# A change to a kernel

A Trainium2 kernel in Tile for eight cores. Each change is traced through the code before it is run; then its result is given, and at the end why.

## The inputs

From the reference program:

~~~python
D_MODEL = 2048
BATCH = 1
SEQ = 256
DEPTH = 2
HEAD_DIM = 128
A_HEADS = 6
A_HALF = HEAD_DIM // 2
A_WIDTH = A_HEADS * HEAD_DIM
B_HEADS = 6
B_WIDTH = B_HEADS * HEAD_DIM
B_Q_RANK = 512
B_KV_RANK = 256
IDX_HEADS = 16
IDX_DIM = 64
TOPK_MAX = 256
C_GROUPS = 4
C_GROUP_DIM = 128
C_WIDTH = C_GROUPS * C_GROUP_DIM
CHUNK = 128
MIX_WIDTH = A_WIDTH + B_WIDTH + C_WIDTH
IN_SIZES = (A_WIDTH, A_WIDTH, A_WIDTH, B_Q_RANK, B_KV_RANK, IDX_DIM, IDX_HEADS, C_WIDTH, C_WIDTH)
IN_COLS = sum(IN_SIZES)
MEM_LEN = 256
X_HEADS = 4
X_DIM = 128
FFN_HIDDEN = ((-(-8 * D_MODEL // 3) + 255) // 256) * 256
REL_BUCKETS = 32
REL_MAX_DIST = 128
REL_HEADS = A_HEADS + B_HEADS
Q_BLOCK = 128
EPS = 1e-6
kernel_name = "hybrid_diffattn_dsa_gmlp_block"
_drawn_inputs = setup_float32
def setup_float32(seed: int = 0) -> dict:
    key = jax.random.key(0)
    ks = iter(jax.random.split(key, 40))
    f32 = jnp.float32
    def nrm(shape, scale):
        return jax.random.normal(next(ks), shape, f32) * scale
    def gain(shape):
        return 1.0 + 0.05 * jax.random.normal(next(ks), shape, f32)
    L = DEPTH
    return {
        "x": nrm((BATCH, SEQ, D_MODEL), 1.0),
        "mem": nrm((BATCH, MEM_LEN, D_MODEL), 1.0),
        "rel_bias": nrm((REL_BUCKETS, REL_HEADS), 0.5),
        "mix_pre_g": gain((L, D_MODEL)),
        "mix_post_g": gain((L, D_MODEL)),
        "w_in": nrm((L, D_MODEL, IN_COLS), D_MODEL ** -0.5),
        "w_out": nrm((L, MIX_WIDTH, D_MODEL), MIX_WIDTH ** -0.5),
        "a_lambda": nrm((L, 4, A_HALF), 0.1),
        "a_sub_g": gain((L, HEAD_DIM)),
        "b_cq_g": gain((L, B_Q_RANK)),
        "b_ckv_g": gain((L, B_KV_RANK)),
        "b_w_uq": nrm((L, B_Q_RANK, B_HEADS, HEAD_DIM), B_Q_RANK ** -0.5),
        "b_w_qidx": nrm((L, B_Q_RANK, IDX_HEADS, IDX_DIM), B_Q_RANK ** -0.5),
        "b_w_uk": nrm((L, B_KV_RANK, B_HEADS, HEAD_DIM), B_KV_RANK ** -0.5),
        "b_w_uv": nrm((L, B_KV_RANK, B_HEADS, HEAD_DIM), B_KV_RANK ** -0.5),
        "c_ln_g": gain((L, C_WIDTH)),
        "c_ln_b": nrm((L, C_WIDTH), 0.02),
        "c_w_s": nrm((L, C_GROUPS, CHUNK, CHUNK), CHUNK ** -0.5),
        "c_b_s": 1.0 + nrm((L, C_GROUPS, CHUNK), 0.1),
        "x_pre_g": gain((L, D_MODEL)),
        "x_post_g": gain((L, D_MODEL)),
        "mem_g": gain((L, D_MODEL)),
        "x_wq": nrm((L, D_MODEL, X_HEADS, X_DIM), D_MODEL ** -0.5),
        "x_wkv": nrm((L, D_MODEL, 2, X_HEADS, X_DIM), D_MODEL ** -0.5),
        "x_wo": nrm((L, X_HEADS, X_DIM, D_MODEL), (X_HEADS * X_DIM) ** -0.5),
        "f_pre_g": gain((L, D_MODEL)),
        "f_post_g": gain((L, D_MODEL)),
        "f_w_gu": nrm((L, D_MODEL, 2, FFN_HIDDEN), D_MODEL ** -0.5),
        "f_w_down": nrm((L, FFN_HIDDEN, D_MODEL), FFN_HIDDEN ** -0.5),
    }
def setup_float32(seed=0):
    import zlib
    import numpy as np
    out = dict(_drawn_inputs(seed))
    spreads = {}
    factors = {'c_ln_g': 2.936, 'c_ln_b': 6.375, 'b_ckv_g': 3.322}
    for name, (base, spread) in spreads.items():
        noise = np.random.default_rng([zlib.crc32(name.encode()), seed]).standard_normal(out[name].shape)
        drawn = base * np.exp(spread * noise) if base else spread * noise
        out[name] = __import__('jax').numpy.asarray(drawn.astype(out[name].dtype))
    for name, factor in factors.items():
        out[name] = (out[name] * factor).astype(out[name].dtype)
    return out
def setup_inputs():
    return {k: jnp.asarray(v).astype(jnp.bfloat16) for k, v in setup_float32(0).items()}
~~~

## The kernel

This version passes the check below. Parts that the changes do not touch are left out, as marked.

~~~python
import math
import numpy as np
import concourse.bass as bass
from concourse import mybir
F32 = mybir.dt.float32
F16 = mybir.dt.float16
I32 = mybir.dt.int32
BF = mybir.dt.bfloat16
ALU = mybir.AluOpType
ACTF = mybir.ActivationFunctionType
AX = mybir.AxisListType
GROUPS = [list(range(8))]
# ... lines 13 to 38 left out
def kernel(tc, ins, outs):
# ... lines 40 to 42 left out
    V, A, GP = nc.vector, nc.scalar, nc.gpsimd
# ... lines 44 to 50 left out
    for c in range(8):
# ... lines 52 to 56 left out
        for r in range(128):
            cc_np[c, r, 256 + r % 32] = 1.0
            cd_np[c, r % 32, 512 + r] = 1.0
            for hh in range(2):
                for par in range(2):
                    cc_np[c, r, 288 + hh * 8 + (r // 32) * 2 + par] = 1.0
# ... lines 63 to 72 left out
    with contextlib.ExitStack() as es:
# ... lines 74 to 78 left out
        s1 = es.enter_context(tc.sbuf_pool(name="s1", bufs=1))
        pp = es.enter_context(tc.psum_pool(name="pp", bufs=8))
        def ps(dt=F32):
            return pp.tile([128, 512 if dt == F32 else 1024], dt, tag="ps", name="ps", bufs=7)
        def pl_():
            return pp.tile([128, 512], F32, tag="pl", name="pl", bufs=1)
        def mm(o, l, r, start, stop):
            nc.tensor.matmul(o, l, r, start=start, stop=stop)
        def chain(o, terms):
            n = len(terms)
            for i, (l, r) in enumerate(terms):
                mm(o, l, r, i == 0, i == n - 1)
        def PR(P2):
            return ((0, 0), (0, 1), (1, 0)) if P2 == 2 else ((0, 0),)
# ... lines 93 to 98 left out
        identb = cst.tile([128, 128], BF, name="identb")
        V.tensor_copy(identb[:], identf[:])
# ... lines 101 to 115 left out
        def warm(rhs, n):
            p = ps()
            for _ in range(n):
                mm(p[:, 0:256], identb[:], rhs, True, True)
# ... lines 120 to 127 left out
        def load_win(l):
# ... lines 129 to 141 left out
                    ld(576, 42, pid * 42 + 2816)
            def rest(i, after, ks=(0, 8)):
                c0, off = ((0, h * 128), (128, h * 128 + 768), (384, h * 128 + 1536))[i]
                if after is not None:
                    for k0 in ks:
                        gate(w[0:1, k0, c0:c0 + 1], after)
                ld(c0, 128, off, ks)
            return w, first, rest
        def load_b1(l, after):
            qx = w2.tile([128, 4, 1024], BF, name=f"qx{l}", offset=25920)
            if after is not None:
                gate(qx[0:1, 0, 0:1], after)
            sync.dma_start(out=qx[:], in_=ins["b_w_qidx"][l].rearrange("(k p) g d -> p k (g d)", p=128))
            return qx
        def load_b2(l, after):
            uk = w2.tile([128, 2, 768], BF, name=f"uk{l}", offset=34112)
            if after is not None:
                gate(uk[0:1, 0, 0:1], after)
            sync.dma_start(out=uk[:], in_=ins["b_w_uk"][l].rearrange("(k p) h d -> p k (h d)", p=128))
            uq = w2.tile([128, 4, 768], BF, name=f"uq{l}", offset=19776)
            if after is not None:
                gate(uq[0:1, 0, 0:1], after)
            sync.dma_start(out=uq[:], in_=ins["b_w_uq"][l].rearrange("(k p) h d -> p k (h d)", p=128))
            ukT = w2.tile([128, 6, 256], BF, name=f"ukT{l}", offset=40256)
            return uq, uk, ukT
        def load_uv(l, after):
            uv = w2.tile([128, 2, 768], BF, name=f"uv{l}", offset=37184)
            if after is not None:
                gate(uv[0:1, 0, 0:1], after)
# ... lines 171 to 182 stand in the diff
                gate(w[0:1, 0, 0:1], after)
            sync.dma_start(out=w[:], in_=ins["w_out"][l].rearrange("(k p) c -> p k c", p=128))
            return w
        def load_wkv(l, after):
            w = wp.tile([128, 16, 128], BF, tag="wkv", name="wkv")
            if after is not None:
                gate(w[0:1, 0, 0:1], after)
            sync.dma_start(out=w[:], in_=ins["x_wkv"][l].rearrange("(k p) a b e -> p k (a b e)", p=128))
            return w
        def load_x(l, g0, g1, g2):
            wq = big.tile([128, 16, 512], BF, tag="xg", name="wq")
            wo = big.tile([128, 4, 2048], BF, tag="wo", name="wo")
            for k0 in (0, 4):
                gate(wq[0:1, k0, 0:1], g0)
            yield wq, wo
            for k0 in (8, 12):
                gate(wq[0:1, k0, 0:1], g1)
            yield
            for k0 in range(4):
                gate(wo[0:1, k0, 0:1], g2)
            for k0 in (0, 4, 8, 12):
                sync.dma_start(out=wq[:, k0:k0 + 4, :], in_=ins["x_wq"][l, k0 * 128:(k0 + 4) * 128].rearrange("(k p) h e -> p k (h e)", p=128))
            for k0 in range(4):
                sync.dma_start(out=wo[:, k0, :], in_=ins["x_wo"][l, k0])
        def gate(dst, src):
            GP.tensor_copy(dst, src)
        def load_f(l, after):
            gu = []
            for q in range(4):
                g = w2.tile([128, 4, 1408], BF, name=f"gu{l}_{q}", offset=q * 11264)
                gate(g[0:1, 0, 0:1], after)
                sync.dma_start(out=g[:], in_=ins["f_w_gu"][l, q * 512:(q + 1) * 512].rearrange("(k p) c f -> p k (c f)", p=128))
                gu.append(g)
# ... lines 216 to 244 left out
        def rpow_ops(out_, x, V=V):
# ... lines 246 to 251 left out
            if V is GP:
# ... lines 253 to 270 left out
        def rms_sum(src3, ones):
            K = src3.shape[1]
            p = ps()
            mm(p[:, 0:32], onesr[:], epsr[:], True, False)
# ... lines 275 to 277 left out
            for i in range(nh):
# ... lines 279 to 281 left out
                mm(p[:, 0:32], ones[:], red[:, i, :], False, i == nh - 1)
# ... lines 283 to 290 left out
        def norm_split(src3, l, gname, s16, P2, E=None):
# ... lines 292 to 294 left out
        def norm_phases(src3, l, gname, s16, P2, E=None, E2=None, RP=None):
# ... lines 296 to 299 left out
            if RP is None:
                yield rpow_ops(r[:], p[:, 0:32])
            else:
                yield
                ms_ = st.tile([128, 32], F32, tag="rms", name="ms_", bufs=1)
                A.copy(ms_[:], p[:, 0:32])
                yield rpow_ops(r[:], ms_[:], RP)
            E2 = E2 or V
            E2.tensor_tensor(out=s16[:, 0], in0=u[:], in1=bt(r, 16), op=ALU.mult)
            if P2 == 2:
                w = s1.tile([128, 16, 32], F32, tag="dx", name="u2")
                (GP if E2 is GP else E or GP).tensor_tensor(out=w[:], in0=u[:], in1=bt(r, 16), op=ALU.mult)
                E2.tensor_sub(s16[:, 1], w[:], s16[:, 0])
        class Residual:
# ... lines 314 to 318 left out
            def half(self, i, d):
# ... lines 320 to 323 left out
            def finish(self, h):
                self.p = ps()
                mm(self.p[:, 0:32], onesr[:], epsr[:], True, False)
                for i in range(2):
                    mm(self.p[:, 0:32], ones2048[:], self.red[:, i, :], False, i == 1)
# ... lines 329 to 333 left out
        def split_ps(dst, p, P2, scale=None):
            if scale is None:
                A.copy(dst(0), p)
                if P2 == 2:
                    V.tensor_sub(dst(1), p, dst(0))
            else:
                A.mul(dst(0), p, scale)
                if P2 == 2:
                    V.scalar_tensor_tensor(out=dst(1), in0=p, scalar=scale, in1=dst(0), op0=ALU.mult, op1=ALU.subtract)
        def softmax(p_ps, rows, n, e):
            m = st.tile([128, 2], F32, tag="sm_m", name="sm_m")
            V.tensor_reduce(out=m[0:rows, 0:1], in_=p_ps, axis=AX.X, op=ALU.max, negate=True)
            A.activation(e, p_ps, ACTF.Exp, bias=m[0:rows, 0:1], accum_out=m[0:rows, 1:2])
            r = st.tile([128, 1], F32, tag="sm_r", name="sm_r")
            V.reciprocal(r[0:rows, :], m[0:rows, 1:2])
            return r
        def ident_for(dt):
            return identf if dt == F32 else identh
        h = cst.tile([128, 16, 32], F32, name="h")
        memT = cst.tile([128, 16, 32], F32, name="memT")
        def to_T(src, dst):
            pt = ps(BF)
            for k in range(16):
                nc.tensor.transpose(pt[:, k * 32:(k + 1) * 32], src[:, k * 128:(k + 1) * 128], identb[0:32, 0:32])
            V.tensor_copy(dst[:], pt[:, 0:512].rearrange("p (k t) -> p k t", k=16))
        to_T(xown, h)
        pt = ps(BF)
        nc.tensor.transpose(pt[:, 0:32], g0[:], identb[0:32, 0:32])
        V.tensor_copy(G[:, 0:32], pt[:, 0:32])
# ... lines 363 to 387 left out
        lamt = s1.tile([128, 8, 64], BF, tag="at", name="lamt")
# ... lines 389 to 393 left out
        def small_prep():
            for tl, base, n in ((gB, 160, 96), (gA, 32, 126)):
                pt = ps(BF)
                nc.tensor.transpose(pt[:, 0:n], tl[0:n, :], identb[0:n, 0:n])
                V.tensor_copy(G[:, base:base + n], pt[:, 0:n])
            to_T(memown, memT)
            CT["e4"] = cc32[:, 0:256].rearrange("p (a b) -> p a b", a=2)
            CT["sel"] = cc32[:, 256:288]
            CT["hm"] = cc32[:, 288:304]
            cb = cst.tile([32, 640], BF, name="cb")
            A.copy(cb[:], cd32[:])
# ... lines 405 to 407 left out
        def bias_tables():
            ohb = s1.tile([32, 512], BF, tag="acc", name="ohb")
            GP.tensor_copy(ohb[:], ohf[:])
            pt = ps()
            mm(pt[0:6, :], rb_b[:, 6:12], ohb[:], True, True)
            tB = s1.tile([6, 512], BF, tag="work", name="tB")
            V.tensor_add(tB[:], pt[0:6, :], negt[0:6, :])
            pt = ps()
            mm(pt[0:1, :], rb_b[:, 12:13], ohb[:], True, True)
            tA = s1.tile([1, 512], BF, tag="kidT", name="tA")
            V.tensor_add(tA[:], pt[0:1, :], negt[0:1, :])
# ... lines 419 to 424 left out
        def bias_read():
            biasB = cst.tile([128, 2, 256], BF, name="biasB")
            boff = 255 - pid * 32
            for hh in range(6):
                sync.dma_start(out=biasB[(hh % 4) * 32:(hh % 4) * 32 + 32, hh // 4, :],
# ... lines 430 to 434 left out
            return biasA, biasB
        def prep_scalars():
# ... lines 437 to 443 left out
            A.activation(le[:], ls[:], ACTF.Exp)
            for l in range(2):
# ... lines 446 to 453 left out
                res.append((nlam, subg, wm))
            return res
        def prep_spatial(pre):
            wmTs = []
            for l in range(2):
                nlam, subg, wm = pre[l]
                pt = ps(BF)
                for g in range(4):
                    for hf in range(2):
                        o = (hf * 4 + g) * 32
                        nc.tensor.transpose(pt[:, o:o + 32], wm[:, g, hf, :], identb[0:32, 0:32])
                wmT = cst.tile([128, 2, 4, 32], BF, name=f"wmT{l}")
                A.copy(wmT[:].rearrange("p a g t -> p (a g t)"), pt[:, 0:256])
                wmTs.append(wmT)
            yield
            for l in range(2):
                nlam, subg, wm = pre[l]
                wmT = wmTs[l]
                pt = ps()
                for hf in range(2):
                    mm(pt[:, 0:128], ones1[:], wmT[:, hf].rearrange("p g t -> p (g t)"), hf == 0, hf == 1)
                Z = cst.tile([128, 4, 32], F32, name=f"Z{l}")
                V.tensor_tensor(out=Z[:], in0=pt[:, 0:128].rearrange("p (g t) -> p g t", g=4), in1=bg(l, "lnb"), op=ALU.mult)
# ... lines 477 to 484 left out
        def gelu_ops(dst, x, shape):
# ... lines 486 to 493 left out
            return [lambda: A.square(v1, x),
                    lambda: V.tensor_scalar(out=v1, in0=v1, scalar1=GC1, scalar2=1.0, op0=ALU.mult, op1=ALU.add),
                    lambda: V.tensor_tensor(out=v1, in0=v1, in1=x, op=ALU.mult),
                    lambda: A.activation(v2, v1, ACTF.Tanh, scale=GC0),
# ... lines 498 to 512 left out
        def mem_T(P2, kva):
            for hh in range(4):
                pt = ps(F16)
                for a in range(P2):
                    for b in range(2):
                        nc.tensor.transpose(pt[:, (a * 2 + b) * 128:(a * 2 + b + 1) * 128], kva[:, 4 + hh, a, b * 128:(b + 1) * 128], identh[:])
                A.copy(kva[:, 4 + hh, 0:P2, :].rearrange("p a m -> p (a m)"), pt[:, 0:256 * P2])
        PREP = [None, None]
        mh = None
        for l in range(2):
            P2 = 2 if l == 0 else 1
            SD = F32 if l == 0 else F16
# ... lines 525 to 553 left out
            def projp(p, c0, M, a, ks=range(16)):
                for k in ks:
                    mm(p[0:M, 0:256], win[:, k, c0:c0 + M], xg[:, a, :, k, :], a == 0 and k == 0, a == 1 and k == 15)
            if l == 0:
# ... lines 558 to 560 left out
                PRE = prep_scalars()
# ... lines 562 to 565 left out
            nT = s1.tile([128, 256], F32, tag="nT", name="nT")
            A.copy(nT[0:106, :], pn[0:106, 0:256])
            projp(pT, 256, 128, 1, range(4))
            pn2 = ps()
            for tt in range(2):
                nc.tensor.transpose(pn2[:, tt * 106:(tt + 1) * 106], nT[0:106, tt * 128:(tt + 1) * 128], identf[0:106, 0:106])
            projp(pT, 256, 128, 1, range(4, 16))
            tsend = s1.tile([128, 8, 32], F32, tag="mAs", name="tsend")
            if l == 0:
                mh, mph = mem_norm(0)
                next(mph)
                psp = prep_spatial(PRE)
# ... lines 578 to 582 left out
            A.copy(cvr[:], pn3[:, :, 0:64])
# ... lines 584 to 587 left out
            A.copy(tsend[:].rearrange("p s t -> p (s t)"), pT[:, 0:256])
            if l == 0:
                next(psp)
# ... lines 591 to 595 left out
            if l == 1:
                win_rest(0, None)
            win_rest(1, g_n)
            uq, uk, ukT = load_b2(l, g_n)
            win_rest(2, g_n)
            uv = load_uv(l, g_n)
            if l == 0:
                biasA, biasB = bias_read()
            if l == 0:
                wkv = load_wkv(l, g_n)
                wout = load_out(l, nrec[0:1, 0, 0, 0:1])
            else:
                wkv, wout = W["wkv"], W["wout"]
            AD = F32 if l == 0 else F16
            pq = ps()
            todo = {c0: [(a, k) for a in range(P2) for k in range(16)] for c0 in (0, 128, 384)}
            def fill(p_, c0, n):
                for _ in range(min(n, len(todo[c0]))):
                    a, k = todo[c0].pop(0)
                    mm(p_[:, 0:256], win[:, k, c0:c0 + 128], xg[:, a, :, k, :], a == 0 and k == 0, a == P2 - 1 and k == 15)
            fill(pq, 0, 12 if l == 0 else 16)
            V.tensor_tensor(out=cqn[:], in0=trec[:, 0:4, :], in1=bg(l, "cq"), op=ALU.mult)
            A.copy(cqs[:, 0], cqn[:])
            V.tensor_sub(cqs[:, 1], cqn[:], cqs[:, 0])
            sqq = s1.tile([128, 16, 32], F32, tag="sq", name="sqq")
            redq = st.tile([128, 2, 32], F32, tag="red", name="redq")
            A.square(sqq[:, 0:4], trec[:, 0:4, :])
            V.tensor_reduce(out=redq[:, 0, :], in_=sqq[:, 0:4].rearrange("p k t -> p t k"), axis=AX.X, op=ALU.add)
            gcu = s1.tile([128, 4, 32], F32, tag="gcu", name="gcu")
# ... lines 625 to 633 stand in the diff
            qi = s1.tile([128, 8, 32], F32, tag="qi", name="qi")
            A.copy(qi[:].rearrange("p j t -> p (j t)"), p[:, 0:256])
            kid = s1.tile([128, 2, 2, 64], F32, tag="kid", name="kid")
            V.tensor_copy(kid[:, :, :, 0:38], nrec[:, 6, :, 4:42].unsqueeze(2).broadcast_to([128, 2, 2, 38]))
            V.tensor_copy(kid[:, :, :, 38:64], nrec[:, 7, :, 0:26].unsqueeze(2).broadcast_to([128, 2, 2, 26]))
            cat = s1.tile([128, 2, 256], F32, tag="cat", name="cat")
            GP.tensor_copy(cat[:, :, 0:252].rearrange("p a (r f) -> p a r f", r=6), nrec[:, 0:6, :, 0:42].rearrange("p r a f -> p a r f"))
            GP.tensor_copy(cat[:, :, 252:256], nrec[:, 6, :, 0:4])
            if l == 0:
                for f in next(mph):
                    f()
                for _ in mph:
                    pass
            for f in gof[4:6]:
                f()
            pw = ps()
            for tt in range(2):
                mm(pw[:, 0:16], CT["e4"][:, tt, :], nrec[:, 7, tt, 26:42], tt == 0, tt == 1)
            pk2 = ps()
            for tt in range(2):
                nc.tensor.transpose(pk2[:, tt * 128:(tt + 1) * 128], kid[:, tt].rearrange("p j f -> p (j f)"), identf[:])
            wpr = s1.tile([128, 16], F32, tag="wpr", name="wpr")
            V.tensor_tensor(out=wpr[:], in0=pw[:, 0:16], in1=CT["hm"], op=ALU.mult)
            kidT = s1.tile([128, 256], F32, tag="kidT", name="kidT")
            V.tensor_copy(kidT[:], pk2[:, 0:256])
# ... lines 659 to 665 stand in the diff
            for tt in range(2):
                cj = st.tile([128, 256], F32, tag="sm_s", name="cj")
                A.activation(cj[:], cat[:, tt, :], ACTF.Square, accum_out=cs[:, tt:tt + 1])
            csum = s1.tile([128, 2], F32, tag="csum", name="csum")
            nmean = s1.tile([128, 2], F32, tag="nmean", name="nmean")
            b3 = s1.tile([128, 2], F32, tag="b3", name="b3")
            nb = s1.tile([128, 2], F32, tag="nb", name="nb")
            cval = [nrec[:, :, tt, 42:106] for tt in range(2)]
            def c_junk():
                return s1.tile([128, 8, 64], F32, tag="cvc", name="cjk")
# ... lines 676 to 689 stand in the diff
            for fs_ in zip(rpow_ops(rq[:], prq[:, 0:32]), rpow_ops(cs[:], cs[:])):
                for f in fs_:
                    f()
            rqs = st.tile([128, 32], F32, tag="rqs", name="rqs")
            V.tensor_scalar(out=rqs[:], in0=rq[:], scalar1=128 ** -0.5, scalar2=None, op0=ALU.mult)
            rls = []
# ... lines 696 to 709 stand in the diff
                if P2 == 2:
# ... lines 711 to 717 stand in the diff
                mm(psc[0:32, 0:256], CT["sel"], rls[q][:], False, q == 1)
            qb = s1.tile([128, 2, 192], F16, tag="qb", name="qb")
            pqb = ps()
# ... lines 721 to 728 stand in the diff
            work = s1.tile([32, 256], F32, tag="work", name="work")
            mx = s1.tile([32, 8, 8], F32, tag="mx", name="mx")
            cur = psc[0:32, 0:256]
            def a_logits(t, m):
                n = 128 * (t + 1)
                p = ps()
                mm(p[:, 0:n], identb[:], biasA[:, t, 0:n], True, False)
                mm(p[:, 0:n], qA[m * 64:(m + 1) * 64, t * 128:(t + 1) * 128], kA[m * 64:(m + 1) * 64, 0:n], False, True)
                return p
            rows_of = (128, 64)
            vh = s1.tile([128, 2, 2, 512], F16, tag="vh", name="vh")
            for i in range(8):
                if i == 1:
                    if P2 == 2:
                        V.tensor_sub(qb[:, 1], pqb[:, 0:192], qb[:, 0])
                    pql = ps()
# ... lines 745 to 751 stand in the diff
                        for rb in range(2):
# ... lines 753 to 769 stand in the diff
                    for tt in range(2):
                        A.activation(c_junk()[:], cval[tt], ACTF.Square, bias=nmean[:, tt:tt + 1], accum_out=b3[:, tt:tt + 1])
                    GP.tensor_scalar(out=b3[:], in0=b3[:], scalar1=1.0 / 512, scalar2=EPS, op0=ALU.mult, op1=ALU.add)
                    for f in rpow_ops(b3[:], b3[:], GP):
                        f()
                    GP.tensor_tensor(out=nb[:], in0=nmean[:], in1=b3[:], op=ALU.mult)
                if i < 7:
                    V.match_replace(out=work[:], in_to_replace=mx[:, i, :], in_values=cur, imm_value=-3.0e38)
                    cur = work[:]
            seln = s1.tile([32, 256], BF, tag="seln", name="seln")
# ... lines 780 to 795 stand in the diff
                    GP.tensor_scalar(out=cvcs[tt][:].rearrange("p (r f) -> p r f", r=8), in0=cval[tt], scalar1=b3[:, tt:tt + 1], scalar2=nb[:, tt:tt + 1], op0=ALU.mult, op1=ALU.add)
                    GP.tensor_copy(vh[:, 0, tt, :], cvcs[tt][:])
                    GP.tensor_sub(vh[:, 1, tt, :], cvcs[tt][:], vh[:, 0, tt, :])
                else:
                    GP.tensor_scalar(out=vh[:, 0, tt, :].rearrange("p (r f) -> p r f", r=8), in0=cval[tt], scalar1=b3[:, tt:tt + 1], scalar2=nb[:, tt:tt + 1], op0=ALU.mult, op1=ALU.add)
# ... lines 801 to 807 stand in the diff
                return m
            nlam, subg = PRE[l][0:2]
            at = s1.tile([128, 2, 256], SD, tag="at", name="at")
            eps_a = st.tile([128, 2], F32, tag="epsa", name="eps_a")
            def a_max(t):
                n = 128 * (t + 1)
                return [sm_max(pa[(t, m)][:, 0:n], 128) for m in range(2)]
            def a_exp(t, m2):
                n = 128 * (t + 1)
                es_ = []
                for m in range(2):
                    e = st.tile([128, 256], F32, tag=f"ea{m}", name="ea")
                    A.activation(e[:, 0:n], pa[(t, m)][:, 0:n], ACTF.Exp, bias=m2[m][:, 0:1], accum_out=m2[m][:, 1:2])
                    es_.append(e)
                return es_
            def a_comb(t, m2, es_):
                n = 128 * (t + 1)
                r2 = st.tile([128, 1], F32, tag="r2", name="r2")
                V.reciprocal(r2[:], m2[1][:, 1:2])
# ... lines 827 to 836 stand in the diff
                e = st.tile([128, 256], F32, tag="eb", name="eb")
                A.activation(e[0:rows, :], plg[rt][0:rows, 0:256], ACTF.Exp, bias=ms[rt][0:rows, 0:1], accum_out=ms[rt][0:rows, 1:2])
                es_b.append(e)
            for rt in range(2):
                rows = rows_of[rt]
                e = es_b[rt]
                r_ = st.tile([128, 1], F32, tag="sm_r", name="sm_r")
                V.reciprocal(r_[0:rows, :], ms[rt][0:rows, 1:2])
                e2 = e if SD == F32 else st.tile([128, 256], F16, tag="eb2", name="eb2")
                e2s.append(e2)
                if rt == 0:
# ... lines 848 to 879 stand in the diff
            V.tensor_tensor(out=y[:], in0=y[:], in1=gcu[:], op=ALU.mult)
            mCs = s1.tile([128, 2, 4, 32], F16, tag="mCs", name="mCs")
            V.tensor_copy(mCs[:, 0], y[:])
            if P2 == 2:
                V.tensor_sub(mCs[:, 1], y[:], mCs[:, 0])
            blk.gather(mCg[:, :, 0:P2].rearrange("p r a k t -> p r (a k t)"), mCs[:, 0:P2].rearrange("p a k t -> p (a k t)"))
            ol = [s1.tile([128, 2, 192], F16, tag=f"ol{rb}", name="ol") for rb in range(2)]
# ... lines 887 to 903 stand in the diff
            mm(po[:, 128:256], atT[:, 256:384], vA[:, 1, :], False, True)
            mem_kv_p = pl_()
            kvt = [(wkv[:, k, :], mg[:, a, :, k, :], a == 0 and k == 0, a == P2 - 1 and k == 15) for a in range(P2) for k in range(16)]
            def kvf(n):
                for _ in range(min(n, len(kvt))):
                    mm(mem_kv_p[:, 0:256], *kvt.pop(0))
            oq = st.tile([128, 256], F32, tag="sm_s", name="oq")
            oss = st.tile([128, 2], F32, tag="oss", name="oss")
            oN = st.tile([128, 256], SD, tag="ea0", name="oN")
            for t in range(2):
                A.activation(oq[:, t * 128:(t + 1) * 128], po[:, t * 128:(t + 1) * 128], ACTF.Square, accum_out=oss[:, t:t + 1])
            kvf(8)
            V.scalar_tensor_tensor(out=oss[:], in0=oss[:], scalar=1.0 / 128, in1=eps_a[:], op0=ALU.mult, op1=ALU.add)
# ... lines 917 to 923 stand in the diff
            mAs = s1.tile([128, 2, 256], F16, tag="mAs", name="mAs")
            split_ps(lambda a: mAs[:, a], pr[:, 0:256], P2, subg[:, 0:1])
            blk.gather(mA[:, :, 0:P2].rearrange("p r a t -> p r (a t)"), mAs[:, 0:P2].rearrange("p a t -> p (a t)"))
            kvf(8)
            osend = s1.tile([128, 8, 2, 32], F32, tag="osend", name="osend")
            kvs = s1.tile([128, 2, 256], F16, tag="acc", name="kvs")
            lx = load_x(l, mAs[0:1, 0, 0:1], osend[0:1, 0, 0, 0:1], kvs[0:1, 0, 0:1])
            wq, wo = next(lx)
            pj = [ps(), ps()]
            order = [(k, a) for k in (12, 13, 14, 15) for a in range(P2)], [(k, a) for k in (6, 7, 8, 9, 10, 11) for a in range(P2)], [(k, a) for k in (0, 1, 2, 3, 4, 5) for a in range(P2)]
            for gi, grp in enumerate(order):
                for j in range(2):
                    for n, (k, a) in enumerate(grp):
                        rhs = mA[:, k, a, :] if k < 6 else (mBg[:, :, a, k - 6, :] if k < 12 else mCg[:, :, a, k - 12, :])
                        mm(pj[j][:, 0:256], wout[:, k, j * 128:(j + 1) * 128], rhs, gi == 0 and n == 0, gi == 2 and n == len(grp) - 1)
            V.tensor_copy(osend[:, :, 0, :], pj[0][:, 0:256].rearrange("p (s t) -> p s t", s=8))
            A.copy(osend[:, :, 1, :], pj[1][:, 0:256].rearrange("p (s t) -> p s t", s=8))
            blk.a2a(orec[:].rearrange("p r j t -> p r (j t)"), osend[:].rearrange("p s j t -> p s (j t)"))
            next(lx)
            kvf(len(kvt))
            mem_send(P2, mem_kv_p, kva, blk, kvs)
            next(lx, None)
            res = Residual(l, "mix_post")
            for i in range(2):
                res.half(i, orec[:].rearrange("p r j t -> p (r j) t")[:, 8 * i:8 * i + 8])
            gu = load_f(l, orec[0:1, 0, 0, 0:1])
            res.finish(h)
            hs = st.tile([128, 2, 16, 32], F16, tag="xsrc", name="hs")
            norm_split(h[:], l, "x_pre", hs, P2)
# ... lines 953 to 956 left out
            for a in range(P2):
                for hh in range(4):
                    for k in range(16):
                        n += 1
                        mm(p[:, hh * 32:(hh + 1) * 32], wq[:, k, hh * 128:(hh + 1) * 128], hs[:, a, k, :], n == 1, n == 64 * P2)
# ... lines 962 to 964 left out
            for hh in range(4):
                chain(pl[hh * 32:(hh + 1) * 32, 0:256], [(qx_[:, a, hh * 32:(hh + 1) * 32], kva[:, hh, b, :]) for a, b in PR(P2)])
# ... lines 967 to 969 left out
            A.mul(e2[:], e[:], r_[:, 0:1])
            pt0 = ps(SD)
            for b in range(2):
                nc.tensor.transpose(pt0[:, b * 128:(b + 1) * 128], e2[:, b * 128:(b + 1) * 128], ident_for(SD)[:])
# ... lines 974 to 976 left out
            for hh in range(4):
                chain(p[:, hh * 32:(hh + 1) * 32], [(kva[:, 4 + hh, a, b * 128:(b + 1) * 128], pxT[:, c, b, hh * 32:(hh + 1) * 32]) for b in range(2) for a, c in PR(P2)])
# ... lines 979 to 981 left out
            for i in range(2):
                p = ps()
                n = 0
                for a in range(P2):
                    for d in range(8):
                        for hh in range(4):
                            n += 1
                            mm(p[:, d * 32:(d + 1) * 32], wo[:, hh, (8 * i + d) * 128:(8 * i + d + 1) * 128], os_[:, a, hh * 32:(hh + 1) * 32], n == 1, n == 32 * P2)
                res.half(i, p[:, 0:256].rearrange("p (k t) -> p k t", t=32))
# ... lines 991 to 996 left out
            CH = 16 // NC
# ... lines 998 to 1013 left out
            for i in range(6):
                M = 128 if i < 5 else 64
                pgu = [ps(), ps()]
                for a in range(P2):
                    for c in range(2):
                        for k in range(16):
                            mm(pgu[c][0:M, 0:256], gu[k // 4][:, k % 4, c * 704 + i * 128:c * 704 + i * 128 + M], fg[:, a, :, k, :], a == 0 and k == 0, a == P2 - 1 and k == 15)
# ... lines 1021 to 1026 left out
                A.activation(th[0:M], pgu[0][0:M, 0:256], ACTF.Tanh, scale=0.5)
                V.scalar_tensor_tensor(out=th[0:M], in0=th[0:M], scalar=1.0, in1=pgu[0][0:M, 0:256], op0=ALU.add, op1=ALU.mult)
                V.scalar_tensor_tensor(out=th[0:M], in0=th[0:M], scalar=0.5, in1=pgu[1][0:M, 0:256], op0=ALU.mult, op1=ALU.mult)
                A.copy(aT[0:M, i, 0, :], th[0:M])
# ... lines 1031 to 1035 left out
            def dsum_step():
                q, prec = waiting.pop(0)
                V.tensor_reduce(out=dsum[:, q * CH:(q + 1) * CH, :].rearrange("p k t -> p (k t)"), in_=prec.rearrange("p r k t -> p (k t) r"), axis=AX.X, op=ALU.add)
                if (q + 1) * CH in (8, 16):
                    i = (q + 1) * CH // 8 - 1
                    res.half(i, dsum[:, 8 * i:8 * i + 8])
            for q4 in range(16 // CH):
                part = s1.tile([128, 8, CH, 32], RD, tag=("osend", "orec")[q4 % 2], name="part")
                pds = [ps() for _ in range(CH)]
                for ig in (range(0, 5), range(5, 6)):
                    for kk in range(CH):
                        d = q4 * CH + kk
                        for i in ig:
                            M = 128 if i < 5 else 64
                            for a in range(P2):
                                mm(pds[kk][:, 0:256], dn[i // 4][0:M, i % 4, d * 128:(d + 1) * 128], aT[0:M, i, a, :], i == 0 and a == 0, i == 5 and a == P2 - 1)
                for kk in range(CH):
                    (A.copy if kk % 2 else V.tensor_copy)(part[:, :, kk, :], pds[kk][:, 0:256].rearrange("p (s t) -> p s t", s=8))
                prec = precs[q4]
                blk.a2a(prec.rearrange("p r k t -> p r (k t)"), part[:].rearrange("p s k t -> p s (k t)"))
                waiting.append((q4, prec))
# ... lines 1057 to 1065 left out
        for q4 in range(4):
            pt = ps()
            for kk in range(4):
                k = q4 * 4 + kk
                nc.tensor.transpose(pt[0:32, kk * 128:(kk + 1) * 128], h[:, k, :], identf[:])
            (A.copy if q4 % 2 else V.tensor_copy)(hb[:, q4 * 512:(q4 + 1) * 512], pt[0:32, :])
# ... lines 1072 to 1077 left out
~~~

## The check

Each version is built for the chip and then run in the instruction-level simulator with its race detector on. The run must end, and the outputs must be finite and agree with the reference within bounds. A version can fail by a data race, a semaphore race, a deadlock, NaN or inf, wrong values, a read of memory that it has not written, or a refusal by the build. The simulator fills memory that was never written with NaN and refuses most reads of bytes that still belong to an earlier tile. Tile gives a tile its slot at its first write; tiles of one tag take their slots in the order in which the code first writes them, while other ready work may be reordered; a deadlock over slots is found when the kernel is built.

## Change 1, to the kernel above

~~~diff
--- before.py
+++ after.py
@@ -171,12 +171,11 @@
             sync.dma_start(out=uv[:], in_=ins["b_w_uv"][l].rearrange("(k p) h d -> p k (h d)", p=128))
             return uv
         def make_ukT(uk, ukT):
-            for q in range(2):
-                pt = ps(BF)
+            for q, pt in enumerate((ps(BF), ps(BF))):
                 for hh in range(3):
                     for rb in range(2):
                         nc.tensor.transpose(pt[:, (hh * 2 + rb) * 128:(hh * 2 + rb + 1) * 128], uk[:, rb, (q * 3 + hh) * 128:(q * 3 + hh + 1) * 128], identb[:])
-                A.copy(ukT[:, q * 3:q * 3 + 3, :].rearrange("p h r -> p (h r)"), pt[:, 0:768])
+                yield lambda q=q, pt=pt: A.copy(ukT[:, q * 3:q * 3 + 3, :].rearrange("p h r -> p (h r)"), pt[:, 0:768])
         def load_out(l, after):
             w = wp.tile([128, 16, 256], BF, tag="wout", name="wout")
             if after is not None:
@@ -625,9 +624,6 @@
             gof = gelu_ops(gcu[:], trec[:, 4:8, :], [128, 4, 32])
             for f in gof[0:4]:
                 f()
-            if l == 0:
-                for _ in psp:
-                    pass
             p = ps()
             for j in range(8):
                 chain(p[:, j * 32:(j + 1) * 32], [(qx[:, k, j * 128:(j + 1) * 128], cqs[:, a, k, :]) for k in range(4) for a in range(2)])
@@ -659,7 +655,7 @@
             prq = ps()
             mm(prq[:, 0:32], onesr[:], epsr[:], True, False)
             mm(prq[:, 0:32], ones512[:], redq[:, 0, :], False, True)
-            fill(pq, 0, 6)
+            fill(pq, 0, 2)
             wrow = s1.tile([128, 2, 2], F32, tag="wrow", name="wrow")
             V.tensor_reduce(out=wrow[:], in_=wpr[:].rearrange("p (h j par) -> p par h j", h=2, j=4), axis=AX.X, op=ALU.add)
             cs = st.tile([128, 2], F32, tag="cs", name="cs")
@@ -676,14 +672,13 @@
             for tt in range(2):
                 A.activation(c_junk()[:], cval[tt], ACTF.Identity, accum_out=csum[:, tt:tt + 1])
             GP.tensor_scalar(out=nmean[:], in0=csum[:], scalar1=-1.0 / 512, scalar2=None, op0=ALU.mult)
-            pds = []
-            for par in range(2):
-                pd = ps()
-                b0 = par * 64
-                for half in range(2):
-                    mm(pd[:, half * 256:(half + 1) * 256], qi[b0:b0 + 64, half * 4:half * 4 + 4, :], kidT[b0:b0 + 64, :], True, True)
-                pds.append(pd)
-            fill(pq, 0, 32)
+            pds = [ps(), ps()]
+            for half in range(2):
+                for par in range(2):
+                    b0 = par * 64
+                    mm(pds[half][:, par * 256:(par + 1) * 256], qi[b0:b0 + 64, half * 4:half * 4 + 4, :], kidT[b0:b0 + 64, :], True, True)
+            evs = [f for f in make_ukT(uk, ukT)]
+            fill(pq, 0, 8)
             qA = s1.tile([128, 256], AD, tag="qA", name="qA")
             V.tensor_scalar(out=cs[:], in0=cs[:], scalar1=1.0 / 256, scalar2=EPS, op0=ALU.mult, op1=ALU.add)
             rq = st.tile([128, 32], F32, tag="rsc", name="rsc", bufs=3)
@@ -696,14 +691,18 @@
             rl2 = []
             for par in range(2):
                 rl = s1.tile([128, 256], F32, tag=("pT", "ol0")[par], name="rl")
-                A.activation(rl[:], pds[par][:, 256:512], ACTF.Relu)
+                A.activation(rl[:], pds[1][:, par * 256:(par + 1) * 256], ACTF.Relu)
                 ac = s1.tile([128, 256], F32, tag=("atT", "acc")[par], name="ac")
-                V.tensor_scalar(out=ac[:], in0=pds[par][:, 0:256], scalar1=0.0, scalar2=wrow[:, par, 0:1], op0=ALU.max, op1=ALU.mult)
+                V.tensor_scalar(out=ac[:], in0=pds[0][:, par * 256:(par + 1) * 256], scalar1=0.0, scalar2=wrow[:, par, 0:1], op0=ALU.max, op1=ALU.mult)
                 rl2.append(rl)
                 rls.append(ac)
             for par in range(2):
                 V.scalar_tensor_tensor(out=rls[par][:], in0=rl2[par][:], scalar=wrow[:, par, 1:2], in1=rls[par][:], op0=ALU.mult, op1=ALU.add)
-            A.mul(qA[:], pq[:, 0:256], 0.125)
+            if l == 0:
+                for _ in psp:
+                    pass
+            for f in evs:
+                f()
             ck = s1.tile([128, 2, 2, 256], F16, tag="ck", name="ck")
             for tt in range(2):
                 A.mul(ck[:, 0, tt, :], cat[:, tt, :], cs[:, tt:tt + 1])
@@ -711,7 +710,8 @@
                     A.mul(cat[:, tt, :], cat[:, tt, :], cs[:, tt:tt + 1])
                     GP.tensor_sub(ck[:, 1, tt, :], cat[:, tt, :], ck[:, 0, tt, :])
             pk = ps()
-            fill(pk, 128, 2 if l == 0 else 6)
+            if l == 1:
+                fill(pk, 128, 4)
             psc = pl_()
             mm(psc[0:32, 0:256], identb[0:32, 0:32], CT["caus"], True, False)
             for q in range(2):
@@ -721,8 +721,11 @@
             for hh in range(6):
                 chain(pqb[:, hh * 32:(hh + 1) * 32], [(uq[:, k, hh * 128:(hh + 1) * 128], cqs[:, a, k, :]) for k in range(4) for a in range(P2)])
             A.copy(qb[:, 0], pqb[:, 0:192])
-            make_ukT(uk, ukT)
-            fill(pk, 128, 6 * P2)
+            if l == 0:
+                fill(pq, 0, 4)
+            else:
+                A.mul(qA[:], pq[:, 0:256], 0.125)
+                fill(pk, 128, 4)
             qlf = s1.tile([128, 2, 192], F32, tag="qlf", name="qlf")
             ql = s1.tile([128, 2, 2, 192], F16, tag="ql", name="ql")
             kA = s1.tile([128, 256], AD, tag="kA", name="kA")
@@ -745,7 +748,7 @@
                     for rb in range(2):
                         for hh in range(6):
                             chain(pql[:, rb * 192 + hh * 32: rb * 192 + hh * 32 + 32], [(ukT[:, hh, rb * 128:(rb + 1) * 128], qb[:, a, hh * 32:hh * 32 + 32]) for a in range(P2)])
-                    fill(pk, 128, 32)
+                    fill(pk, 128, 0 if l == 0 else 16)
                     ckT = s1.tile([128, 2, 2, 256], F16, tag="ckT", name="ckT")
                     for a in range(P2):
                         p = ps(F16)
@@ -753,17 +756,22 @@
                             for tt in range(2):
                                 nc.tensor.transpose(p[:, (rb * 2 + tt) * 128:(rb * 2 + tt + 1) * 128], ck[:, a, tt, rb * 128:(rb + 1) * 128], identh[:])
                         A.copy(ckT[:, a].rearrange("p b s -> p (b s)"), p[:, 0:512])
-                        if a == 0:
-                            A.copy(kA[:], pk[:, 0:256])
-                    pa = {(t, m): a_logits(t, m) for t in (1, 0) for m in range(2)}
-                    pv = ps()
-                    fill(pv, 384, 6 if l == 0 else 0)
+                    if l == 1:
+                        A.copy(kA[:], pk[:, 0:256])
+                        pv = ps()
+                        fill(pv, 384, 6)
+                        pa = {(t, m): a_logits(t, m) for t in (1, 0) for m in range(2)}
+                        fill(pv, 384, 6)
+                    else:
+                        fill(pq, 0, 32)
+                        A.mul(qA[:], pq[:, 0:256], 0.125)
+                        fill(pk, 128, 8)
                 V.max(out=mx[:, i, :], in_=cur)
-                if i in (3, 4):
-                    rb = i - 3
+                if i in (2, 3):
+                    rb = i - 2
                     V.scalar_tensor_tensor(out=qlf[:, rb].rearrange("p (h t) -> p h t", t=32), in0=pql[:, rb * 192:(rb + 1) * 192].rearrange("p (h t) -> p h t", t=32),
                                            scalar=gcol(l, "ckv")[:, rb:rb + 1], in1=bt(rqs, 6), op0=ALU.mult, op1=ALU.mult)
-                if i == 4:
+                if i == 3:
                     A.copy(ql[:, 0], qlf[:])
                     if P2 == 2:
                         GP.tensor_sub(ql[:, 1], qlf[:], ql[:, 0])
@@ -780,16 +788,28 @@
             V.tensor_scalar(out=seln[:], in0=psc[0:32, 0:256], scalar1=mx[:, 7, 7:8], scalar2=NEG, op0=ALU.is_lt, op1=ALU.mult)
             for a in range(P2):
                 blk.gather(mg[:, a].rearrange("p r k t -> p r (k t)"), mh[:, a].rearrange("p k t -> p (k t)"))
-            plg = []
-            for rt in range(2):
-                rows = rows_of[rt]
-                p = ps()
-                mm(p[0:rows, 0:256], identb[0:rows, 0:rows], biasB[0:rows, rt, :], True, False)
-                for rb in range(2):
-                    for a, b in PR(P2):
-                        mm(p[0:rows, 0:256], ql[:, a, rb, rt * 128:rt * 128 + rows], ckT[:, b, rb, :], False, False)
-                plg.append(p)
-            fill(pv, 384, 4 if l == 0 else 16)
+            plg = [ps(), ps()]
+            pairs = PR(P2)
+            for sel in (pairs[0:2], pairs[2:3]):
+                for rt in range(2):
+                    rows = rows_of[rt]
+                    p = plg[rt]
+                    if sel is not pairs[2:3] and sel[0] == (0, 0):
+                        mm(p[0:rows, 0:256], identb[0:rows, 0:rows], biasB[0:rows, rt, :], True, False)
+                    for a, b in sel:
+                        for rb in range(2):
+                            mm(p[0:rows, 0:256], ql[:, a, rb, rt * 128:rt * 128 + rows], ckT[:, b, rb, :], False, False)
+            if l == 0:
+                fill(pk, 128, 16)
+            else:
+                fill(pv, 384, 16)
+                vT = s1.tile([128, 256], AD, tag="nT", name="vT")
+                A.copy(vT[:], pv[:, 0:256])
+                vA = s1.tile([128, 2, 128], AD, tag="vA", name="vA")
+                pv2 = ps(AD)
+                for tt in range(2):
+                    nc.tensor.transpose(pv2[:, tt * 128:(tt + 1) * 128], vT[:, tt * 128:(tt + 1) * 128], ident_for(AD)[:])
+                A.copy(vA[:].rearrange("p a d -> p (a d)"), pv2[:, 0:256])
             cvcs = [s1.tile([128, 512], F32, tag=("cvc", "u")[tt], name="cvc") for tt in range(2)]
             for tt in range(2):
                 if P2 == 2:
@@ -801,7 +821,13 @@
             for rt in range(2):
                 rows = rows_of[rt]
                 mm(plg[rt][0:rows, 0:256], CT["rep"][:, 0:rows], seln[:], False, True)
-            fill(pv, 384, 16)
+            if l == 0:
+                fill(pk, 128, 32)
+                A.copy(kA[:], pk[:, 0:256])
+                pv = pl_()
+                fill(pv, 384, 4)
+                pa = {(t, m): a_logits(t, m) for t in (1, 0) for m in range(2)}
+                fill(pv, 384, 8)
             def sm_max(p_ps, rows):
                 m = st.tile([128, 2], F32, tag="sm_n", name="sm_n", bufs=8)
                 V.tensor_reduce(out=m[0:rows, 0:1], in_=p_ps, axis=AX.X, op=ALU.max, negate=True)
@@ -827,10 +853,12 @@
                 V.tensor_scalar(out=r2[:], in0=r2[:], scalar1=nlam[:, 0:1], scalar2=m2[0][:, 1:2], op0=ALU.mult, op1=ALU.mult)
                 V.scalar_tensor_tensor(out=at[:, t, 0:n], in0=es_[1][:, 0:n], scalar=r2[:, 0:1], in1=es_[0][:, 0:n], op0=ALU.mult, op1=ALU.add)
                 V.scalar_tensor_tensor(out=eps_a[:, t:t + 1], in0=m2[0][:, 1:2], scalar=EPS, in1=m2[0][:, 1:2], op0=ALU.mult, op1=ALU.mult)
-            am1, am0 = a_max(1), a_max(0)
-            ae1, ae0 = a_exp(1, am1), a_exp(0, am0)
+            if l == 1:
+                am1, am0 = a_max(1), a_max(0)
+                ae1, ae0 = a_exp(1, am1), a_exp(0, am0)
             ms = [sm_max(plg[rt][0:rows_of[rt], 0:256], rows_of[rt]) for rt in range(2)]
-            a_comb(1, am1, ae1)
+            if l == 1:
+                a_comb(1, am1, ae1)
             es_b, e2s = [], []
             for rt in range(2):
                 rows = rows_of[rt]
@@ -848,32 +876,44 @@
                     A.mul(e2[0:rows, :], e[0:rows, :], r_[0:rows, 0:1])
                 else:
                     V.tensor_scalar(out=e2[0:rows, :], in0=e[0:rows, :], scalar1=r_[0:rows, 0:1], scalar2=None, op0=ALU.mult)
-            a_comb(0, am0, ae0)
+            if l == 0:
+                am1, am0 = a_max(1), a_max(0)
+                ae1 = a_exp(1, am1)
+            else:
+                a_comb(0, am0, ae0)
             pT_ = s1.tile([128, 2, 2, 192], F16, tag="pT", name="pT")
             pt0 = ps(SD)
             for rt in range(2):
                 rows = rows_of[rt]
                 for b in range(2):
                     nc.tensor.transpose(pt0[:, b * 192 + rt * 128: b * 192 + rt * 128 + rows], e2s[rt][0:rows, b * 128:(b + 1) * 128], ident_for(SD)[0:rows, 0:rows])
-            fill(pv, 384, 32)
             A.copy(pT_[:, 0].rearrange("p b q -> p (b q)"), pt0[:, 0:384])
+            if l == 0:
+                ae0 = a_exp(0, am0)
+                a_comb(1, am1, ae1)
             if P2 == 2:
                 V.tensor_sub(pT_[:, 1].rearrange("p b q -> p (b q)"), pt0[:, 0:384], pT_[:, 0].rearrange("p b q -> p (b q)"))
-            vT = s1.tile([128, 256], AD, tag="nT", name="vT")
-            V.tensor_copy(vT[:], pv[:, 0:256])
+            fill(pv, 384, 10)
             nlam, subg, wmT, Z = PREP[l]
             pc = ps()
             for g in range(4):
                 chain(pc[:, g * 32:(g + 1) * 32], [(vh[:, a, hf, g * 128:(g + 1) * 128], wmT[:, hf, g, :]) for hf in range(2) for a in range(P2)])
             pA = ps(SD)
             idt = ident_for(SD)
-            nc.tensor.transpose(pA[:, 128:256], at[:, 1, 0:128], idt[:])
-            nc.tensor.transpose(pA[:, 256:384], at[:, 1, 128:256], idt[:])
-            nc.tensor.transpose(pA[:, 0:128], at[:, 0, 0:128], idt[:])
             atT = s1.tile([128, 384], SD, tag="atT", name="atT")
+            def at_T():
+                nc.tensor.transpose(pA[:, 128:256], at[:, 1, 0:128], idt[:])
+                nc.tensor.transpose(pA[:, 256:384], at[:, 1, 128:256], idt[:])
+                nc.tensor.transpose(pA[:, 0:128], at[:, 0, 0:128], idt[:])
+            if l == 1:
+                at_T()
             pPV = ps()
             for rb in range(2):
                 chain(pPV[:, rb * 192:(rb + 1) * 192], [(ck[:, a, b, rb * 128:(rb + 1) * 128], pT_[:, c, b, :]) for b in range(2) for a, c in PR(P2)])
+            fill(pv, 384, 32)
+            if l == 0:
+                a_comb(0, am0, ae0)
+                at_T()
             y = s1.tile([128, 4, 32], F32, tag="y", name="y")
             V.tensor_tensor(out=y[:], in0=pc[:, 0:128].rearrange("p (g t) -> p g t", g=4), in1=bg(l, "lng"), op=ALU.mult)
             V.tensor_add(y[:], y[:], Z[:])
@@ -887,17 +927,20 @@
             for rb in range(2):
                 split_ps(lambda a: ol[rb][:, a], pPV[:, rb * 192:(rb + 1) * 192], P2, gcol(l, "ckv")[:, rb:rb + 1])
             A.copy(atT[:], pA[:, 0:384])
-            vA = s1.tile([128, 2, 128], AD, tag="vA", name="vA")
-            pv2 = ps(AD)
-            for tt in range(2):
-                nc.tensor.transpose(pv2[:, tt * 128:(tt + 1) * 128], vT[:, tt * 128:(tt + 1) * 128], ident_for(AD)[:])
-            A.copy(vA[:].rearrange("p a d -> p (a d)"), pv2[:, 0:256])
             pUV = ps()
             for hh in range(6):
                 chain(pUV[:, hh * 32:(hh + 1) * 32], [(uv[:, rb, hh * 128:(hh + 1) * 128], ol[rb][:, a, hh * 32:(hh + 1) * 32]) for rb in range(2) for a in range(P2)])
             mBs = s1.tile([128, 2, 6, 32], F16, tag="nsend", name="mBs")
             split_ps(lambda a: mBs[:, a].rearrange("p h t -> p (h t)"), pUV[:, 0:192], P2)
             blk.gather(mBg[:, :, 0:P2].rearrange("p r a k t -> p r (a k t)"), mBs[:, 0:P2].rearrange("p a k t -> p (a k t)"))
+            if l == 0:
+                vT = s1.tile([128, 256], AD, tag="nT", name="vT")
+                A.copy(vT[:], pv[:, 0:256])
+                vA = s1.tile([128, 2, 128], AD, tag="vA", name="vA")
+                pv2 = ps(AD)
+                for tt in range(2):
+                    nc.tensor.transpose(pv2[:, tt * 128:(tt + 1) * 128], vT[:, tt * 128:(tt + 1) * 128], ident_for(AD)[:])
+                A.copy(vA[:].rearrange("p a d -> p (a d)"), pv2[:, 0:256])
             po = ps()
             mm(po[:, 0:128], atT[:, 0:128], vA[:, 0, :], True, True)
             mm(po[:, 128:256], atT[:, 128:256], vA[:, 0, :], True, False)
@@ -917,7 +960,7 @@
             rpow(oss[:], oss[:])
             for t in range(2):
                 A.mul(oN[:, t * 128:(t + 1) * 128], po[:, t * 128:(t + 1) * 128], oss[:, t:t + 1])
-            kvf(8)
+            kvf(8 if l == 0 else 3)
             pr = ps(SD)
             for t in range(2):
                 nc.tensor.transpose(pr[:, t * 128:(t + 1) * 128], oN[:, t * 128:(t + 1) * 128], idt[:])
~~~

### Trace

1. The diff, hunk by hunk.
 - `make_ukT` becomes a generator over two `ps(BF)` tiles. It yields the evacuations.
 - The early `for _ in psp` loop goes.
 - `fill(pq, 0, 6)` becomes 2.
 - `pds` changes from one tile per `par` to one tile per `half`. `evs` is collected there, and the pq fill becomes 8.
 - The `pds` readers are re-indexed, and `psp` and `evs` are run after them. `qA`'s copy leaves this place.
 - The `pk` fills are split by layer. `qA` moves after `pqb` (l=1) or into `i == 1` (l=0).
 - In `i == 1`, `kA`, `pv` and `pa` split by layer. `qlf`/`ql` move to i = 2, 3.
 - `plg` is reordered. In l=1 `vT`, `pv2` and `vA` come early.
 - In l=0, `kA`, `pv = pl_()` and `pa` come after `seln`.
 - The softmax stages and `at_T` are split by layer. In l=0 `vT`/`vA` come after the mB gather. One `kvf` count becomes 3.

2. `make_ukT`: does any evacuation capture the wrong tile, or does ukT get read early? `lambda q=q, pt=pt:` binds per trip. The list comprehension issues 6 transposes into each of two tiles (768 BF columns of 1024, 1536 bytes, one bank). `for f in evs: f()` writes ukT q=0 then q=1, before `chain(pql...)` reads ukT at i = 1. Closed.

3. `psp`: its remainder forms Z, and `nlam, subg, wmT, Z = PREP[l]` comes far later. Its shown tiles are `pt = ps()` and a cst tile. Lines 477-484 are left out, so any scratch tag there is not judged.

4. `fill` counts. Does any product run after its reader, or go missing?
 - Layer 0, P2=2, 32 terms each.
 - pq: 12+2+8+4 = 26, then `fill(pq, 0, 32)` gives the last 6, then `A.mul(qA...)`.
 - pk: 0 at the first call in `i == 1`, then 8, 16, and the last 8 at `fill(pk, 128, 32)`, then `A.copy(kA...)`.
 - pv: 4+8+10+10 = 32, then `A.copy(vT...)`.
 - Layer 1, 16 terms.
 - pq: 16 at once.
 - pk: 4+4+8 before kA.
 - pv: 6+6+4 before vT. The later fills of pv find an empty list.
 - Each chain starts at (0,0) and stops at its last term. Closed.

5. `pds`, the altered matmuls. Passing code: `pd = ps()` per par, and both halves of that par go to that tile. New code:
 `for half in range(2): for par in range(2): b0 = par * 64; mm(pds[half][:, par * 256:(par + 1) * 256], qi[b0:b0 + 64, ...], kidT[b0:b0 + 64, :], True, True)`.
 By hand:
 - (half 0, par 0): operand partitions 0-63, output pds[0] columns 0-255.
 - (0,1): operand partitions 64-127, output pds[0] columns 256-511.
 - (1,0): partitions 0-63, pds[1] columns 0-255.
 - (1,1): partitions 64-127, pds[1] columns 256-511.
 Each tile is 512 fp32, 2 KiB, one bank. The output covers all 128 partitions (4×32 stationary columns), hence all four quadrants.
 Values first: `start=True` twice in one bank clears bits and not data, and neither group accumulates later, so columns 0-255 stay. The readers `pds[1][:, par*256...]` for Relu and `pds[0][:, par*256...]` for the max agree with the new layout. The arithmetic is right.

6. Are the two writers of one bank ordered in time? Per the Trainium skill's TensorE page, the row tile follows where `lhsT`/`rhs` start in SBUF, and matmuls in distinct row groups run concurrently, a few ns apart. Partitions 0-63 and 64-127 are disjoint row groups. (0,0) and (0,1) are adjacent in the code, so both stream into bank pds[0] together, and likewise for pds[1]. The skill's PSUM page says that different row tiles may not access one PSUM bank at the same time, that software must synchronise them, and that two such TensorE writes into one bank and quadrant raise `PSUM_COLLISION` even at disjoint columns. Matmul program order on PE does not close this, since the skill names this pair as the exception. Tile gives two TensorE instructions queue order only, and exempts different row tiles from its bank safety; each should have its own PSUM tile.

7. Does anything stand between them? No wait, and no instruction of another engine, links (0,0) to (0,1). The inputs qi and kidT are ready for all four at once. Each output names different columns. Other mixed-height groups differ: `a_logits` issues a 128-row bias product and then a 64-row product, whose row groups overlap. Its two `m` values (rows 0 and 64) have separate tiles. `psc` mixes 32 rows and 128 rows, which overlap too. The disjoint pair in one bank is new here, and it is the fault found.

8. PSUM slots, tag `ps`, 7 buffers. Is there a deadlock?
 - Layer 0 around `psp`: prq, pq, two pds, two ukT tiles and one `pt` make 7 at most, and prq and pds are read before.
 - At `i == 1`: pq, pqb, pql, a ckT tile and pk stay within 7.
 - After `seln`: two plg and four pa make 6, with pk released by kA.
 - Layer 1: pql is done at i = 3, so two plg, four pa and pv make 7. `A.copy(vT...)` reads pv before `pv2` is first written, so it is 7 again.
 - Closed by the vT copy.

9. Tag `pl`, one buffer. In layer 0 psc's last read is `seln`, ahead of pv's first write in `fill(pv, 384, 4)`. vT reads pv before `kvf(8)` first writes `mem_kv_p`. Closed.

10. `plg`, `sel is not pairs[2:3] and sel[0] == (0, 0)`. For P2=1 the second `sel` is the empty tuple. Python has one empty tuple, so the `is not` test is False and `sel[0]` is never evaluated. For P2=2 the first `sel` starts with (0,0) and gives the bias mm with start, and the second starts with (1,0) and gives none. Products (0,0), (0,1), (1,0) appear for both rb. Closed.

11. `qlf`: i = 2 gives rb 0, i = 3 gives rb 1, and ql is copied at i = 3, before plg. Softmax in layer 0: ae1 and ae0 are both live before `a_comb(1)`, as the two `ea` pairs were before. `at_T` follows `a_comb(0)`, and `A.copy(atT...)` follows it. vT reuses tag `nT` after pn2's transposes. ScalarE may read PSUM for vT. Closed.

12. Ranking. Steps 2, 4 and 8 to 11 close on printed lines. Step 6 stands, and it is met in layer 0 at the first pair of `pds` products: two row tiles write one PSUM bank with nothing ordering them. The values would be right if the accesses were serialised, so the expected report is a PSUM bank conflict and not wrong numbers. The doubt is whether the race detector models concurrent row tiles. The forecast is a data race.

Verdict before the run: it fails with a data race (chance of passing: 24 in 100).

### Result

The version failed with a data race.

~~~text
concourse.bass_interp.WorkerRaceCondition: Worker process crashed during simulation: 1 (exit code 1), 3 (exit code 1), 4 (exit code 1), 5 (exit code 1), 6 (exit code 1), 7 (exit code 1), 8 (exit code 1)
Worker 1 raised bass_rust.PsumBankConflict: PSUM bank conflict (core 0): PE WRITE(ps_642) and the earlier PE WRITE(ps_642) both use PSUM bank 0, partitions 0-31, and nothing orders them: the earlier instruction is PE instruction #421 and engine PE is only synchronized with PE instructions through #414. PSUM collision: two Tensor Engine matmuls from different row tiles (stationary operands at SBUF partitions 0 and 64, tiling mode 64x128) write the same PSUM bank quadrant (partitions 0-127 and 0-127) without ordering. The PE array runs different row tiles of one tiling mode concurrently; on trn2 [cut]
Prior Instruction I-644 :  PE Matmult wait:S[Activation_88]>=19 out=[dt.float32@ps_642_set:[[512, 128], [1, 256]]] in=[dt.float32@kidT_619_set:[[256, 64], [1, 256]], dt.float32@qi_583_set:[[256, 64], [1, 128]]] start_tensor_calc=True stop_tensor_calc=True tile_size=(64, 128) tile_position=(0, 0)  layer=timed_kernel
Current Instruction I-645 :  PE Matmult out=[dt.float32@ps_642_set+256:[[512, 128], [1, 256]]] in=[dt.float32@kidT_619_set+16384:[[256, 64], [1, 256]], dt.float32@qi_583_set+16384:[[256, 64], [1, 128]]] start_tensor_calc=True stop_tensor_calc=True tile_size=(64, 128) tile_position=(64, 0)  update:S[PE_88]+=4 layer=timed_kernel
Prior Instruction Traceback:
File "kernel.py", line 679, in kernel
mm(pds[half][:, par * 256:(par + 1) * 256], qi[b0:b0 + 64, half * 4:half * 4 + 4, :], kidT[b0:b0 + 64, :], True, True)
File "kernel.py", line 86, in mm
nc.tensor.matmul(o, l, r, start=start, stop=stop)
~~~

## Trying a fix

Steps 5 and 6 found this fault: I-644 and I-645 are (half 0, par 0) and (half 0, par 1), row tiles (0, 0) and (64, 0), both writing `ps_642`, which is `pds[0]`. The repair gives each `par` its own bank and re-indexes both readers.

~~~diff
--- before.py
+++ after.py
@@ -677,5 +677,5 @@
                 for par in range(2):
                     b0 = par * 64
-                    mm(pds[half][:, par * 256:(par + 1) * 256], qi[b0:b0 + 64, half * 4:half * 4 + 4, :], kidT[b0:b0 + 64, :], True, True)
+                    mm(pds[par][:, half * 256:(half + 1) * 256], qi[b0:b0 + 64, half * 4:half * 4 + 4, :], kidT[b0:b0 + 64, :], True, True)
             evs = [f for f in make_ukT(uk, ukT)]
             fill(pq, 0, 8)
@@ -692,7 +692,7 @@
             for par in range(2):
                 rl = s1.tile([128, 256], F32, tag=("pT", "ol0")[par], name="rl")
-                A.activation(rl[:], pds[1][:, par * 256:(par + 1) * 256], ACTF.Relu)
+                A.activation(rl[:], pds[par][:, 256:512], ACTF.Relu)
                 ac = s1.tile([128, 256], F32, tag=("atT", "acc")[par], name="ac")
-                V.tensor_scalar(out=ac[:], in0=pds[0][:, par * 256:(par + 1) * 256], scalar1=0.0, scalar2=wrow[:, par, 0:1], op0=ALU.max, op1=ALU.mult)
+                V.tensor_scalar(out=ac[:], in0=pds[par][:, 0:256], scalar1=0.0, scalar2=wrow[:, par, 0:1], op0=ALU.max, op1=ALU.mult)
                 rl2.append(rl)
                 rls.append(ac)
~~~

Each `pds` bank is now written by one row tile only, at partition 0 or 64, so queue order suffices, while the half-by-half issue order stays. Two tiles are still first written in the same order, so the slot count of tag `ps` is unchanged. The second `start=True` clears bits, not the finished columns. The remaining risk is a later fault in the rearranged layer 0 stages, hidden by this early stop; the trace closed the printed ones. Chance of passing: 86 in 100.

The patched version passed the check.

The run confirms that one tile per `par` removes the conflict, and that the rest of change 1 passes with it; the patched version was not run on a chip. This cures the fault: each `pds` bank has one row tile, with no wait added. It gives up the layout by half: the Relu on ScalarE and the max on VectorE again read one bank per `par`, so Tile serialises them. The printed code shows no other place to mend.

## Why change 1 failed

The deciding rule is on the Trainium skill's PSUM page and is repeated by the message: different row tiles may not write one bank at once, and software must keep them apart. Before the change, one tile per `par` protected these lines.

A chip would be harmed: the page measured `PSUM_COLLISION`, status 1004, for such pairs at four or more fp32 columns. These have 256.

The trace in hindsight. The forecast was right. Steps 5, 6 and 7 decided it. Step 6 credits the PSUM page with "even at disjoint columns" for two TensorE writes: the page records disjoint columns for pairs of different engines, and for two row tiles it names only one bank and quadrant. The fill sums of step 4 recount correctly (26 + 6, 0 + 8 + 16 + 8 and 4 + 8 + 10 + 10 in layer 0). The result settles step 12's doubt "whether the race detector models concurrent row tiles": it does. Step 3 leaves Z's scratch open on left-out lines. Step 11's live `ea` pairs rest partly on the depth of pool `st`, which is not printed. Step 8's count around `psp` is for two `pds` tiles, and the patched version still has two. Its pass shows that nothing in those steps hid a second fault that the check would report.

To carry over. When matmul outputs are regrouped into shared PSUM tiles, check which partitions each stationary operand starts at: products from row tiles of one tiling mode that share no rows must not write one bank and quadrant without a wait or an explicit drain that makes the second start after the first has completed. Disjoint columns and program order on TensorE are not enough.
